# A change to a kernel

A Trainium2 kernel in Tile for eight cores. Each change is traced through the code before it is run; then its result is given, and at the end why.

## The inputs

From the reference program:

~~~python
D_MODEL = 1024
BATCH = 1
SEQ = 256
DEPTH = 2
CHUNK = 64
D_FF = 2816
MIX_W = 256
N_BRANCH = 4
S5_GROUPS = 16
S5_GROUP_CH = MIX_W // S5_GROUPS
S5_STATE = 64
POOL_WINDOWS = (2, 4, 8, 16)
POOL_GROUP_CH = MIX_W // len(POOL_WINDOWS)
RW_HEAD = 64
RW_HEADS = MIX_W // RW_HEAD
RW_W_RANK = 64
RW_A_RANK = 64
RW_G_RANK = 128
RW_GN_EPS = 64e-5
CONV_W = 3
NORM_EPS = 1e-6
SPLIT_POINTS = tuple(MIX_W * i for i in range(1, 9))
IN_WIDTH = 8 * MIX_W + N_BRANCH * D_MODEL
kernel_name = 'hybrid_gated_s5_pool_rwkv7_shortconv_macaron'
~~~

The reference program's inputs, by name, type and shape, before any split over the cores:

~~~text
x: bfloat16 [1, 256, 1024]
ffn1_norm: bfloat16 [2, 1024]
ffn1_w_gate: bfloat16 [2, 1024, 2816]
ffn1_w_up: bfloat16 [2, 1024, 2816]
ffn1_w_down: bfloat16 [2, 2816, 1024]
mix_norm: bfloat16 [2, 1024]
w_in: bfloat16 [2, 1024, 6144]
s5_lambda_re: bfloat16 [2, 16, 64]
s5_lambda_im: bfloat16 [2, 16, 64]
s5_log_dt: bfloat16 [2, 16]
s5_b_re: bfloat16 [2, 16, 64, 16]
s5_b_im: bfloat16 [2, 16, 64, 16]
s5_c_re: bfloat16 [2, 16, 16, 64]
s5_c_im: bfloat16 [2, 16, 16, 64]
s5_d: bfloat16 [2, 256]
s5_w_glu: bfloat16 [2, 256, 256]
pool_w: bfloat16 [2, 4, 64, 64]
pool_scale: bfloat16 [2, 256]
rwkv_mu_rkv: bfloat16 [2, 3, 256]
rwkv_mu_wag: bfloat16 [2, 3, 1024]
rwkv_w0: bfloat16 [2, 256]
rwkv_w1: bfloat16 [2, 1024, 64]
rwkv_w2: bfloat16 [2, 64, 256]
rwkv_a0: bfloat16 [2, 256]
rwkv_a1: bfloat16 [2, 1024, 64]
rwkv_a2: bfloat16 [2, 64, 256]
rwkv_g1: bfloat16 [2, 1024, 128]
rwkv_g2: bfloat16 [2, 128, 256]
rwkv_k_k: bfloat16 [2, 256]
rwkv_k_a: bfloat16 [2, 256]
rwkv_r_k: bfloat16 [2, 4, 64]
rwkv_ln_w: bfloat16 [2, 256]
rwkv_ln_b: bfloat16 [2, 256]
conv_w: bfloat16 [2, 3, 256]
w_branch: bfloat16 [2, 4, 256, 1024]
w_out: bfloat16 [2, 1024, 1024]
ffn2_norm: bfloat16 [2, 1024]
ffn2_w_gate: bfloat16 [2, 1024, 2816]
ffn2_w_up: bfloat16 [2, 1024, 2816]
ffn2_w_down: bfloat16 [2, 2816, 1024]
final_norm: bfloat16 [1024]
~~~

## The kernel

This version passes the check below. Parts that the changes do not touch are left out, as marked.

~~~python
import math
import numpy as np
import ml_dtypes
import concourse.bass as bass
from concourse import mybir
BF = mybir.dt.bfloat16
F32 = mybir.dt.float32
ACT = mybir.ActivationFunctionType
ALU = mybir.AluOpType
MULT, ADD, SUB, MAX = ALU.mult, ALU.add, ALU.subtract, ALU.max
D, S, F, L = 1024, 256, 2816, 2
FC = F // 8
KAPPA = 0.5 * math.exp(-0.5)
BIG = 2.0 ** 40
LNBIG = 40.0 * math.log(2.0)
MAGIC = 1.5 * 2.0 ** 23
def input_shard_spec():
    c8 = ("core_a", "core_b", "hbm")
    c4 = ("core_a", "core_b")
    return {
        "rwkv_w0": (None, c4), "rwkv_a0": (None, c4), "rwkv_k_k": (None, c4), "rwkv_k_a": (None, c4),
        "rwkv_r_k": (None, c4, None), "rwkv_mu_rkv": (None, None, c4),
# ... lines 23 to 33 left out
def _const_tables():
# ... lines 35 to 50 left out
    MA = [strict, incl, incl]
# ... lines 52 to 59 left out
def kernel(tc, ins, outs):
    nc = tc.nc
    out = outs[0]
    G = [list(range(8))]
    pin = [False]
    class Ordered:
        def __init__(self, eng):
            self.eng = eng
        def __getattr__(self, name):
            f = getattr(self.eng, name)
            if not callable(f):
                return f
            def call(*a, **k):
                r = f(*a, **k)
                if pin[0] and hasattr(r, "ins"):
                    tc.keep_in_program_order(r)
                return r
            return call
    V, A, P = Ordered(nc.vector), Ordered(nc.scalar), Ordered(nc.gpsimd)
    Y = Ordered(nc.sync)
    class T:
        @staticmethod
        def matmul(*a, **k):
            return tc.keep_in_program_order(nc.tensor.matmul(*a, **k))
        @staticmethod
        def transpose(*a, **k):
            return tc.keep_in_program_order(nc.tensor.transpose(*a, **k))
# ... lines 87 to 95 left out
    with ExitStack() as es:
# ... lines 97 to 103 left out
        def ps(shape=(128, 512), dt=F32, name="ps"):
            return pp.tile(list(shape), dt, tag="ps", name=name)
        def psb(shape=(128, 512), dt=F32, name="psb"):
            return pq_.tile(list(shape), dt, tag="psb", name=name)
        def wt(shape, dt, name):
            return kp.tile(list(shape), dt, tag=ALIAS.get(name, name), name=name)
        ALIAS = {"mt0": "lp"}
        rbuf = [xp.tile([128, 2, 8, 128], BF, name=f"rbuf{i}") for i in range(2)]
        hbuf = [xp.tile([128, 8, 256], BF, name=f"hbuf{i}") for i in range(2)]
        ybuf = [[xp.tile([128, 2, 256], BF, name=f"yb{l}_{g}") for g in range(4)] for l in range(L)]
        xr = cp.tile([32, 1024], BF, name="xr")
        Y.dma_start(out=xr[:], in_=ins["x"][0])
        ct = cp.tile([128, ct_np.shape[1] - 384], BF, name="ct")
        idt = cp.tile([128, 384], BF, name="idt")
        nc.scalar.dma_start(out=idt[:], in_=ct_d[:, 0:384])
        o = [0]
        def col(n):
            o[0] += n
            return ct[:, o[0] - n:o[0]]
# ... lines 123 to 128 left out
        MA = col(384).rearrange("p (a t) -> p a t", a=3)
        gr0 = cp.tile([16, 128], BF, name="gr0")
        Y.dma_start(out=gr0[:], in_=ins["ffn1_norm"].rearrange("l (k p) -> (l k) p", p=128))
        s5p = cp.tile([128, 3, 2], BF, name="s5p")
        gr_ = cp.tile([16, 128], BF, name="gr_")
        gr2 = cp.tile([24, 128], BF, name="gr2")
        mur = cp.tile([48, 128], BF, name="mur")
        SHARED = ("gw", "la", "lb", "stk", "rkv", "glu", "s5z", "s5b")
        def src8(src, n=8):
            return src.to_broadcast([1, n])
        def hold(dst, src):
            P.tensor_copy(dst, src)
        def load_mix_a(l, src):
            w = s5w[l]
            def mt(shape, dt, name):
                tag = name if name in SHARED else f"{name}{l}"
                return mp.tile(list(shape), dt, tag=tag, name=f"{name}{l}")
            win = ins["w_in"][l].rearrange("(k p) c -> p k c", p=128)
            rkv = mt([128, 8, 256], BF, "rkv")
            raw = mp.tile([128, 8, 256], BF, tag="lraw", name="lraw")
# ... lines 149 to 169 left out
            def prep_lb(j):
                a, b = ((0, 64), (64, 128), (128, 256))[j]
                V.tensor_tensor(lb[:, :, a:b], raw[:, :, a:b], muf[:, l, j, :].unsqueeze(2).to_broadcast([128, 8, b - a]), MULT)
            def prep_la():
                V.tensor_tensor(la[:], raw[:], lb[:], SUB)
# ... lines 175 to 185 left out
            def prep_sv():
                P.tensor_copy(svf[:], svb[:, :, l])
                P.tensor_scalar(svf[:, 1:2], svf[:, 1:2], 4.0, None, MULT)
                for j in range(3):
                    P.tensor_scalar(cd[:, j, :], ident[0:32, 0:32], svf[:, 2 + j:3 + j], 4.0, MULT, MULT)
                P.tensor_scalar(cd[:, 3, :], ident[0:32, 0:32], svf[:, 0:1], None, MULT)
# ... lines 192 to 195 left out
            def prep_pv():
                V.tensor_copy(pv[0:64, 0:8], pvb[:, :, l])
                V.tensor_scalar(pv[0:64, 8:10], pv[0:64, 0:2], 0.5, None, MULT)
                V.tensor_scalar(pv[0:64, 10:11], pv[0:64, 3:4], -0.5, 1.0, MULT, ADD)
                V.tensor_scalar(pv[0:64, 11:12], pv[0:64, 3:4], 0.5, None, MULT)
                V.tensor_scalar(pv[0:64, 12:15], pv[0:64, 5:8], -1.0, 1.0, MULT, ADD)
                V.tensor_copy(pv[64:128, 0:15], pv[0:64, 0:15])
                V.tensor_scalar(brk[:], blk2[:], pv[:, 4:5], None, MULT)
# ... lines 204 to 210 left out
        def load_mix_b(l, src):
            w = s5w[l]
            def mt(shape, dt, name):
                tag = name if name in SHARED else f"{name}{l}"
                return mp.tile(list(shape), dt, tag=tag, name=f"{name}{l}")
# ... lines 216 to 233 left out
            def prep_glu():
                for q in range(2):
                    for j in range(2):
                        P.tensor_copy(glp[:, q, j, :].rearrange("p (r i) -> p r i", r=8),
                                      glu[:, q, :].rearrange("p (r j i) -> p j r i", r=8, j=2)[:, j])
# ... lines 239 to 244 left out
        def load_s5(l, w):
            def mt(shape, dt, name):
                return mp.tile(list(shape), dt, tag=f"{name}{l}", name=f"{name}{l}")
            f = mt([128, 24], F32, "s5f")
            def c(k):
                return f[:, k:k + 1]
            def prep_a():
                V.tensor_copy(f[:, 0:3], s5p[:, :, l])
                A.activation(c(3), c(2), ACT.Exp)
                V.tensor_tensor(c(4), c(0), c(3), MULT)
                A.activation(c(5), c(4), ACT.Exp)
# ... lines 256 to 275 left out
            def prep_sin():
                A.activation(c(9), c(8), ACT.Sin, scale=2 * math.pi * (1 - 1e-7))
                A.activation(c(10), c(8), ACT.Sin, scale=math.pi)
            def prep_tab():
                A.activation(cs[:], ph[:], ACT.Sin, scale=2 * math.pi * (1 - 1e-7))
                V.reciprocal(c(14), c(13))
# ... lines 282 to 304 left out
            def prep_pe():
                pt = psb([32, 2, 128], BF, "pbt")
                for j in range(2):
                    T.transpose(pt[:, j, :], zb[:, j, :], ident)
                A.copy(bt[:], pt[:])
            def prep_ct():
                pt2 = psb([128, 2, 32], BF, "pct")
                for j in range(2):
                    T.transpose(pt2[:, j, :], s5c[:, j, l, :], ident[0:32, 0:32])
                A.copy(ctt[:, 0, :], pt2[:, 0, :])
                A.activation(ctt[:, 1:3, :], pt2[:], ACT.Copy, scale=-1.0)
# ... lines 316 to 319 left out
        def load_ffn(nm, l, src=None):
            g = wp.tile([128, 8, FC], BF, tag="wg", name="wg")
            u = wp.tile([128, 8, FC], BF, tag="wu", name="wu")
            d = wp.tile([128, 3, 1024], BF, tag="wd", name="wd")
# ... lines 324 to 336 left out
        def load_up(nm, l, u):
            wu = ins[nm + "_w_up"][l].rearrange("(k p) c -> p k c", p=128)
            for h in range(2):
                Y.dma_start(out=u[:, 4 * h:4 * h + 4], in_=wu[:, 4 * h:4 * h + 4])
        def load_down(nm, l, d):
            wd = ins[nm + "_w_down"][l]
            Y.dma_start(out=d[:, 0:2, :], in_=wd[0:256].rearrange("(k p) c -> p k c", p=128))
            Y.dma_start(out=d[0:96, 2, :], in_=wd[256:352])
        ones = cp.tile([128, 128], BF, name="ones")
        V.memset(ones[:], 1.0)
        mhalf = cp.tile([128, 2], F32, name="mhalf")
        V.memset(mhalf[:], -0.5)
        cst = cp.tile([128, 4], F32, name="cst")
# ... lines 350 to 352 left out
        dum = cp.tile([1, 2], F32, name="dum")
        o1f = cp.tile([128, 128], F32, name="o1f")
        V.memset(o1f[:], 1.0)
        shp = [cp.tile([128, 129], F32, name=f"shp{j}") for j in range(2)]
        shp2 = cp.tile([64, 257], F32, name="shp2")
# ... lines 358 to 360 left out
        cz = cp.tile([32, 258], BF, name="cz")
        V.memset(cz[:, 0:2], 0.0)
        cp2 = cp.tile([128, 129], F32, name="cp2")
        V.memset(cp2[:, 0:1], 0.0)
        blk2 = cp.tile([128, 2], BF, name="blk2")
# ... lines 366 to 368 left out
        fil = cp.tile([128, 512], BF, name="fil")
        V.memset(fil[:], 0.0)
        identf = cp.tile([128, 128], F32, name="identf")
        ffw = {0: load_ffn("ffn1", 0)}
        s5b = cp.tile([128, 2, 2, 16], BF, name="s5b")
        s5c = cp.tile([32, 2, 2, 128], BF, name="s5c")
        P.memset(s5c[:], 0.0)
        svb = cp.tile([32, 5, 2], BF, name="svb")
        gnf = cp.tile([128, 56], F32, name="gnf")
        muf = cp.tile([128, 2, 3, 8], BF, name="muf")
        pvb = cp.tile([64, 8, 2], BF, name="pvb")
        lnb = cp.tile([128, 2, 2, 64], BF, name="lnb")
        pwt = cp.tile([128, 2, 256], BF, name="pwt")
        h64 = head * 64
        pvr = cp.tile([32, 64], BF, name="pvr")
# ... lines 384 to 408 left out
        def load_small():
            for j, nm in enumerate(("s5_c_re", "s5_c_im")):
                for g in range(2):
                    Y.dma_start(out=s5c[16 * g:16 * g + 16, j, :, 64 * g:64 * g + 64], in_=ins[nm][:, g].rearrange("l h p -> h l p"))
            for k, off in ((0, mine0), (32, oth0)):
                for j, n in enumerate(("ln_w", "ln_b")):
                    Y.dma_start(out=lnb[:, j, :, k:k + 32], in_=ins["rwkv_" + n][:, bass.ds(off, 32)].unsqueeze(0).to_broadcast([128, 2, 32]))
            Y.dma_start(out=pwt[:], in_=pw_d[bass.ds(head, 1), :, :].rearrange("a (b p) t -> p (a b) t", p=128))
        xt = cp.tile([128, 8, 32], F32, name="xt")
        NSEM = 1 + 6 * 3 + L * 4
        all_out = [t[:] for t in rbuf + hbuf] + [t[:] for l in range(L) for t in ybuf[l]]
        with tc.collective(replica_groups=G, shared_outs=all_out, sems=NSEM) as cc:
            si = [0]
            hi = [0]
            def nsem():
                si[0] += 1
                return cc.sems[si[0] - 1]
            def gather(dst, src):
                s = nsem()
                inc = cc.remote_dma_broadcast_einops(dst[:], src[:], remote_sem=s, repeat="R p f -> S p R f")
                cc.wait_inc(s, inc, acquire=[dst[:]])
            def warm(lhsT, n):
                wps = psb([128, 512], F32, "wps")
                for _ in range(n):
                    T.matmul(wps[:], lhsT=lhsT, rhs=fil[:], start=True, stop=True)
            def preload(func, src):
                A.activation(dum[0:1, 0:1], src, func, scale=0.0, bias=cst[0:1, 2:3])
            def norm(gi, nxt):
# ... lines 437 to 452 left out
                hn = kp.tile([128, 8, 32], BF, tag="hn", name="hn")
                V.tensor_tensor(hn[:], xg[:], rs[:].unsqueeze(1).to_broadcast([128, 8, 32]), MULT)
                return hn
            def norm_gather(gi, nxt, mid=None, nw=6):
                hn = norm(gi, nxt)
                warm(hn[:, 0:4, :].rearrange("p k s -> p (k s)"), nw)
                hb = hbuf[hi[0] % 2]
                hi[0] += 1
                s = nsem()
                inc = cc.remote_dma_broadcast_einops(hb[:], hn[:].rearrange("p k s -> p (k s)"), remote_sem=s, repeat="R p f -> S p R f")
                if mid is not None:
                    mid(hn)
                cc.wait_inc(s, inc, acquire=[hb[:]])
                return hb
            ri = [0]
            def push_reduce(mm, scale, hooks=()):
# ... lines 469 to 471 left out
                for hh in range(2):
                    pt = kp.tile([128, 8, 4, 32], BF, tag=f"part{hh}", name=f"part{hh}")
# ... lines 474 to 495 left out
            def ffn(hb, wts, hooks):
# ... lines 497 to 500 left out
                for c, wi in ((0, 0), (1, 0), (0, 1), (1, 1), (2, 0), (2, 1)):
# ... lines 502 to 506 left out
                    if wi == 0:
                        sg = kp.tile([128, 256], F32, tag=f"sg{c}", name=f"sg{c}")
# ... lines 509 to 518 left out
                def mm(b):
                    if b >= 6:
                        pd = ps([128, 256], F32, f"pd{b}")
                        for c in range(2):
                            T.matmul(pd[:], lhsT=d[:, c, 128 * b:128 * b + 128], rhs=act[:, c, :], start=(c == 0), stop=False)
                    else:
                        pd = pds[b]
                    T.matmul(pd[:], lhsT=d[0:96, 2, 128 * b:128 * b + 128], rhs=act[0:96, 2, :], start=False, stop=True)
                    return pd[:]
                push_reduce(mm, 0.5, list(hooks.get("post", ())) + [lambda: preload(ACT.Sqrt, sg[0:1, 0:1])])
            def proj(dst, wt_, c0, m, hb, last=True):
                for k in range(8):
                    T.matmul(dst, lhsT=wt_[:, k, c0:c0 + m], rhs=hb[:, :, 32 * k:32 * k + 32], start=(k == 0), stop=(last and k == 7))
            def proj_shift(dst, wt_, c0, m, hb):
                d3 = dst.rearrange("p (r s) -> p r s", r=8)
                for k in range(8):
                    T.matmul(d3[:, :, 1:32], lhsT=wt_[:, k, c0:c0 + m], rhs=hb[:, :, 32 * k:32 * k + 31], start=False, stop=False)
                    T.matmul(d3[:, 1:8, 0:1], lhsT=wt_[:, k, c0:c0 + m], rhs=hb[:, 0:7, 32 * k + 31:32 * k + 32], start=False, stop=(k == 7))
            def bcast_y(l, g, src):
                s = nsem()
                dst = ybuf[l][g]
                inc = cc.remote_dma_broadcast_einops(dst[:], src[:], remote_sem=s, repeat="R (j i) f -> S (R i) j f", sizes={"j": 2})
                cc.wait_inc(s, inc, acquire=[dst[:]])
            def mixer(l, hb, w):
                pv = w["pv"]
                def pc(j, p=slice(0, 128)):
                    return pv[p, j:j + 1]
                H = (slice(0, 64), slice(64, 128))
                TQ = (slice(0, 128), slice(128, 256))
# ... lines 548 to 550 left out
                def defer(n, fn):
                    late.append([n, fn])
                def background():
# ... lines 554 to 560 left out
                    def e_stk():
                        A.copy(stks[:], pst[:])
# ... lines 563 to 571 left out
                    def e_bus():
                        A.copy(bus[:], pbu[:])
                        P.tensor_tensor(m[0][:], bus[:, 0, :], cos, MULT)
                        P.tensor_tensor(m[1][:], bus[:, 1, :], sin, MULT)
                        P.tensor_tensor(m[0][:], m[0][:], m[1][:], ADD)
                    def e_bus2():
                        P.tensor_tensor(m[2][:], bus[:, 1, :], cos, MULT)
                        P.tensor_tensor(m[3][:], bus[:, 0, :], sin, MULT)
                        P.tensor_tensor(m[2][:], m[2][:], m[3][:], SUB)
# ... lines 581 to 585 left out
                    def s5_r():
                        V.tensor_tensor_scan(gr[:], mg, m[0][:], 0.0, MULT, ADD)
                    def s5_i():
                        V.tensor_tensor_scan(gi[:], mg, m[2][:], 0.0, MULT, ADD)
                    def s5_n():
                        for j, (a_, b_) in enumerate(((gr, cos), (gr, sin), (gi, sin), (gi, cos))):
                            P.tensor_tensor(n[j][:], a_[:], b_, MULT)
# ... lines 593 to 599 left out
                    def e_pvu():
                        A.activation(shp2[:, 1:257], pvu[0:64, :], ACT.Copy, scale=pc(7, H[0]))
                        A.copy(ubs[:], pvu[64:128, :])
                        V.scalar_tensor_tensor(vv[:], pvu[0:64, :], pc(14, H[0]), shp2[:, 0:256], MULT, ADD)
# ... lines 604 to 607 left out
                    def s5_out():
                        pys = psb([32, 256], F32, "pys")
                        T.matmul(pys[:], lhsT=w["cd"][:, 3, :], rhs=ua[:], start=True, stop=False)
                        for j, k in enumerate((0, 2, 1, 2)):
                            T.matmul(pys[:], lhsT=w["ctt"][:, k, :], rhs=n[j][:], start=False, stop=(j == 3))
                        yq = wt([32, 256], F32, "yq")
                        ga = wt([32, 256], BF, "ga")
                        def g1():
                            A.activation(yq[:], pys[:], ACT.Square, scale=math.sqrt(0.044715))
                        def g1v():
                            V.scalar_tensor_tensor(yq[:], yq[:], 1.0, pys[:], ADD, MULT)
                        def g2():
                            A.activation(yq[:], yq[:], ACT.Tanh, scale=0.7978845608028654)
                            V.scalar_tensor_tensor(ga[:], yq[:], 1.0, pys[:], ADD, MULT)
                            bcast_y(l, 0, ga[:])
                        sv["g"] = [g1, g1v, g2]
                    sv["pys"] = s5_out
                    plg = psb([128, 256], F32, "plg")
                    d3 = plg[:].rearrange("p (r s) -> p r s", r=8)
# ... lines 627 to 642 left out
                    def gate(g):
                        pgt = psb([128, 256], F32, "pgt")
                        for k in range(8):
                            T.matmul(pgt[:], lhsT=w["gw"][:, k, 128 * g:128 * g + 128], rhs=hb[:, :, 32 * k:32 * k + 32], start=(k == 0), stop=(k == 7))
                            yield
                        defer(3, lambda: A.activation(gth[:, g, :], pgt[:], ACT.Tanh, scale=0.5))
# ... lines 649 to 659 left out
                    def e_yd():
                        V.tensor_tensor(yd[:], pcv[:], stks[64:96, :], MULT)
                        bcast_y(l, 3, yd[:])
# ... lines 663 to 676 left out
                    def e_yb():
                        A.activation(yb[:], pyb[:], ACT.Copy, scale=svf[:, 1:2])
                        bcast_y(l, 1, yb[:])
# ... lines 680 to 693 left out
                def conv_in():
                    V.tensor_tensor(cz[:, 2:258], sv["pst"][96:128, :], sv["stks"][32:64, :], MULT)
                bg = background()
                def fill(n):
                    for _ in range(n):
                        end = next(bg, "end") == "end"
                        for e in list(late):
                            e[0] -= 1
                            if e[0] <= 0:
                                late.remove(e)
                                e[1]()
                        if end and not late:
                            break
                prk = ps([128, 256], F32, "prk")
                plw = ps([128, 256], F32, "plw")
                def lerp(j, src, dt):
                    s_ = shp[j]
                    z = wt([128, 128], dt, f"rkvs{j}")
                    A.activation(s_[H[0], 1:129], src[:, 0:128], ACT.Copy, scale=pc(5 + j, H[0]))
                    A.activation(s_[H[1], 0:129], src[:, 127:256], ACT.Copy, scale=pc(5 + j, H[0]))
                    def fin():
                        for q in range(2):
                            V.scalar_tensor_tensor(z[H[q], :], src[:, TQ[q]], pc(12 + j, H[0]), s_[H[q], 0:128], MULT, ADD)
                    return z, fin
                lw = wt([128, 256], BF, "lw")
                def f_plw():
                    proj(plw[:], w["la"], 0, 128, hb, last=False)
                    proj_shift(plw[:], w["lb"], 0, 128, hb)
                def f_lw():
                    A.activation(lw[0:64], plw[0:64], ACT.Tanh)
                    A.copy(lw[64:128], plw[64:128])
# ... lines 725 to 731 left out
                f_lw()
                fill(3)
                psn = psb([128, 2], F32, "psn")
                T.matmul(psn[:], lhsT=k2[:], rhs=blk2[:], start=True, stop=True)
# ... lines 736 to 747 left out
                V.tensor_tensor_scan(cp2[:, 1:129], thw[:], o1f[:], 0.0, ADD, ADD)
                fill(2)
                pr2 = ps([128, 128], F32, "pr2b")
                T.matmul(pr2[:], lhsT=rb2[:].rearrange("p q c -> p (q c)"), rhs=identf[:], start=True, stop=True)
                fill(3)
                tha = wt([128, 128], F32, "tha")
                A.activation(tha[:], pz[1][:], ACT.Tanh, scale=0.5, bias=pc(9))
# ... lines 755 to 764 left out
                AR = wt([128, 2, 128], BF, "AR")
# ... lines 766 to 770 left out
                V.tensor_tensor(Bt[:], bb[:], en[:], MULT)
                fr()
                V.tensor_tensor(AR[:, 1, :], rr[:], ep[:, 1:129], MULT)
                kf = wt([128, 128], F32, "kf")
                A.activation(kf[:], tha[:], ACT.Identity, scale=pc(11), bias=pc(10))
                sv["e_stk"]()
                pN = []
                for q in range(2):
                    p_ = ps([128, 2, 128], F32, f"pN{q}")
                    T.matmul(p_[:, 0, :], lhsT=Bt[H[q]], rhs=AR[H[q], 0, :], start=True, stop=True)
                    T.matmul(p_[:, 1, :], lhsT=AR[H[q], 0, :], rhs=Bt[H[q]], start=True, stop=True)
                    pN.append(p_)
                fill(6)
                sv["e_bus"][0]()
                QQ = []
                for q in range(2):
                    t_ = wt([128, 2, 128], BF, f"QQ{q}")
                    V.tensor_tensor(t_[:], pN[q][:], m8tn, MULT)
                    QQ.append((t_[:, 1, :], t_[:, 0, :]))
                NTd = wt([128, 2, 128], BF, "NTd")
                for q in range(2):
                    V.tensor_tensor(NTd[:, q, :], pN[q][:, 0, :], strict, MULT)
                NL = {}
                def lvl(i, eng=V):
                    t_ = wt([128, 2, 128], BF, f"NL{i}")
                    eng.tensor_tensor(t_[:], NTd[:], lvm[i].unsqueeze(1).to_broadcast([128, 2, 128]), MULT)
                    NL[i] = t_
                lvl(0)
                k32 = wt([128, 128], F32, "k32")
                P.tensor_tensor(k32[:], kk_[:], kf[:], MULT)
                P.tensor_tensor(Kt[:], k32[:], en[:], MULT)
                sv["e_bus"][1]()
                def ar(q):
                    return AR[H[q]].rearrange("p a t -> p (a t)")
                def ev(q, dst, src):
                    if q == 0:
                        V.tensor_copy(dst, src)
                    else:
                        A.copy(dst, src)
                N2, Yq, N4, XX = [None] * 2, [None] * 2, [None] * 2, [None] * 2
                fill(4)
                for q in range(2):
                    n, nt = QQ[q]
                    pq = ps([128, 2, 128], F32, f"pq{q}")
                    T.matmul(pq[:, 0, :], lhsT=nt, rhs=n, start=True, stop=True)
                    T.matmul(pq[:, 1, :], lhsT=n, rhs=nt, start=True, stop=True)
                    N2[q] = wt([128, 2, 128], BF, f"N2{q}")
                    ev(q, N2[q][:], pq[:])
                conv_in()
                lvl(1)
                A128 = wt([128, 128], BF, "A128")
                V.tensor_tensor(A128[:], pN[1][:, 1, :], l128n, MULT)
                dcy = ep[0:64, 128:129]
                A.activation(Bt2[H[1]], Bt[H[0]], ACT.Copy, scale=dcy)
                sv["e_pvu"]()
                fill(3)
                for q in range(2):
                    n, nt = QQ[q]
                    py = ps([128, 2, 128], F32, f"py{q}")
                    T.matmul(py[:, 0, :], lhsT=ident, rhs=ident, start=True, stop=False)
                    T.matmul(py[:, 0, :], lhsT=nt, rhs=ident, start=False, stop=False)
                    T.matmul(py[:, 0, :], lhsT=ident, rhs=N2[q][:, 0, :], start=False, stop=False)
                    T.matmul(py[:, 0, :], lhsT=nt, rhs=N2[q][:, 0, :], start=False, stop=True)
                    T.matmul(py[:, 1, :], lhsT=ident, rhs=ident, start=True, stop=False)
                    T.matmul(py[:, 1, :], lhsT=n, rhs=ident, start=False, stop=False)
                    T.matmul(py[:, 1, :], lhsT=ident, rhs=N2[q][:, 1, :], start=False, stop=False)
                    T.matmul(py[:, 1, :], lhsT=N2[q][:, 0, :], rhs=nt, start=False, stop=True)
                    p4 = ps([128, 128], F32, f"p4{q}")
                    T.matmul(p4[:], lhsT=N2[q][:, 0, :], rhs=N2[q][:, 1, :], start=True, stop=True)
                    Yq[q] = wt([128, 2, 128], BF, f"Y{q}")
                    ev(q, Yq[q][:], py[:])
                    N4[q] = wt([128, 128], BF, f"N4{q}")
                    ev(q, N4[q][:], p4[:])
                sv["s5"][0]()
                fill(2)
                def merge(q, X, Pm, nm, need_x=True):
                    first = Pm is None
                    px = ps([128, 2, 128], F32, f"px{q}")
                    Xn = wt([128, 2, 128], BF, nm)
                    if need_x:
                        T.matmul(px[:, 0, :], lhsT=ident, rhs=X[:, 0, :], start=True, stop=False)
                        T.matmul(px[:, 0, :], lhsT=N4[q][:] if first else X[:, 1, :], rhs=X[:, 0, :] if first else Pm, start=False, stop=True)
                    T.matmul(px[:, 1, :], lhsT=ident, rhs=X[:, 1, :], start=True, stop=False)
                    T.matmul(px[:, 1, :], lhsT=X[:, 0, :] if first else Pm, rhs=N4[q][:] if first else X[:, 1, :], start=False, stop=True)
                    if need_x:
                        ev(q, Xn[:], px[:])
                    else:
                        ev(q, Xn[:, 1, :], px[:, 1, :])
                    return Xn
                for q in range(2):
                    XX[q] = merge(q, Yq[q], None, f"Xa{q}")
                fill(4)
                rk = wt([128, 128], BF, "rk")
                A.activation(Kt2[H[1]], Kt[H[0]], ACT.Copy, scale=dcy)
                def pairs_a():
                    p_ = psb([128, 3, 128], F32, "pka")
                    T.matmul(p_[:, 0:2, :], lhsT=Kt[H[0]], rhs=ar(0), start=True, stop=True)
                    T.matmul(p_[:, 2, :], lhsT=Bt[H[0]], rhs=AR[H[0], 1, :], start=True, stop=True)
                    t_ = wt([128, 3, 128], BF, "SA")
                    sv["SA"] = t_
                    sv["e_SA"] = lambda: V.tensor_tensor(t_[:], p_[:], MA, MULT)
                def pairs_b():
                    p_ = psb([128, 3, 128], F32, "pkb")
                    T.matmul(p_[:, 0:2, :], lhsT=Kt[H[1]], rhs=ar(1), start=True, stop=True)
                    T.matmul(p_[:, 2, :], lhsT=Bt[H[1]], rhs=AR[H[1], 1, :], start=True, stop=True)
                    t_ = wt([128, 3, 128], BF, "SB")
                    sv["SB"] = t_
                    sv["e_SB"] = lambda: V.tensor_tensor(t_[:], p_[:], MA, MULT)
                def pairs_c():
                    p_ = psb([128, 4, 128], F32, "pkc")
                    T.matmul(p_[:, 0:2, :], lhsT=Kt2[H[1]], rhs=ar(1), start=True, stop=True)
                    T.matmul(p_[:, 2, :], lhsT=Bt2[H[1]], rhs=AR[H[1], 1, :], start=True, stop=True)
                    T.matmul(p_[:, 3, :], lhsT=AR[H[1], 0, :], rhs=Bt2[H[1]], start=True, stop=True)
                    t_ = wt([128, 4, 128], BF, "SC")
                    sv["SC"] = t_
                    sv["e_SC"] = lambda: A.activation(t_[:], p_[:], ACT.Copy, scale=BIG)
                def rhs():
                    vt, SA, SB, SC = sv["vt"], sv["SA"], sv["SB"], sv["SC"]
                    p_ = ps([128, 2, 64], F32, "prhs")
                    T.matmul(p_[:, 0, :], lhsT=SA[:, 0, :], rhs=vt[:, 0, :], start=True, stop=True)
                    T.matmul(p_[:, 1, :], lhsT=SC[:, 0, :], rhs=vt[:, 0, :], start=True, stop=False)
                    T.matmul(p_[:, 1, :], lhsT=SB[:, 0, :], rhs=vt[:, 1, :], start=False, stop=True)
                    R = wt([128, 2, 64], BF, "RR")
                    A.copy(R[:], p_[:])
                    sv["R"] = R
                def bonus():
                    pbo = psb([128, 2], F32, "pbo")
                    T.matmul(pbo[:], lhsT=rk[:], rhs=w["brk"][:], start=True, stop=True)
                    bon = wt([128, 2], F32, "bon")
                    A.copy(bon[:], pbo[:])
                    bv = wt([128, 2, 64], F32, "bv")
                    vt = sv["vt"]
                    for q in range(2):
                        V.scalar_tensor_tensor(bv[:, q, :], vt[:, q, :], bon[:, q:q + 1], lnb[:, 1, l, :], MULT, ADD)
                    sv["bv"] = bv
                def bonus_g():
                    gsb, bv = sv["gsb"], sv["bv"]
                    pgb = wt([128, 2, 64], F32, "pgb")
                    lgw = wt([128, 2, 64], F32, "lgw")
                    P.tensor_tensor(lgw[:], gsb[:], lnb[:, 0, l, :].unsqueeze(1).to_broadcast([128, 2, 64]), MULT)
                    P.tensor_tensor(pgb[:], gsb[:], bv[:], MULT)
                    sv["pgb"], sv["lgw"] = pgb, lgw
                wb = w["wb"]
                wo = w["wo"]
                tmp = [wt([128, 256], F32, f"mt{j}") for j in (0, 1, 3)]
                m3 = wt([128, 256], BF, "m3")
                m2 = wt([128, 256], BF, "m2")
                def branch(g, dst, srcs, pool=psb):
                    pb = pool([128, 256], F32, "pbr")
                    for i, src in enumerate(srcs):
                        for q in range(2):
                            T.matmul(pb[:], lhsT=wb[:, g, q, :], rhs=src[:, q, :], start=(i + q == 0), stop=(i == len(srcs) - 1 and q == 1))
                    V.scalar_tensor_tensor(dst, gth[:, g, :], 1.0, pb[:], ADD, MULT)
                for i in range(3):
                    Pms = []
                    for q in range(2):
                        pm = ps([128, 128], F32, f"pm{q}")
                        T.matmul(pm[:], lhsT=NL[i][:, q, :], rhs=XX[q][:, 0, :], start=True, stop=True)
                        Pm = wt([128, 128], BF, f"Pm{q}{i % 2}")
                        ev(q, Pm[:], pm[:])
                        Pms.append(Pm)
                    if i == 1:
                        sv["e_SA"]()
                        sv["e_SC"]()
                    if i == 2:
                        sv["e_SB"]()
                        rhs()
                    fill(2)
                    for q in range(2):
                        XX[q] = merge(q, XX[q], Pms[q][:], f"X{'ba'[i % 2]}{q}", need_x=(i < 2))
                    if i == 0:
                        sv["s5"][1]()
                        sv["s5"][2]()
                        P.tensor_tensor(rk[:], rr[:], k32[:], MULT)
                        lvl(3, P)
                        w["prep_glu"]()
                        fill(2)
                        pairs_a()
                        pairs_c()
                    if i == 1:
                        lvl(2)
                        pairs_b()
                    fill(3)
                SA, SB, SC, R, vt = sv["SA"], sv["SB"], sv["SC"], sv["R"], sv["vt"]
                XT = [XX[q][:, 1, :] for q in range(2)]
                Ys, Us = [], []
                pys0 = ps([128, 64], F32, "pys0")
                T.matmul(pys0[:], lhsT=XT[0], rhs=R[:, 0, :], start=True, stop=True)
                pys1 = ps([128, 192], F32, "pys1")
                T.matmul(pys1[:, 0:64], lhsT=XT[1], rhs=R[:, 1, :], start=True, stop=True)
                T.matmul(pys1[:, 64:192], lhsT=XT[1], rhs=SC[:, 3, :], start=True, stop=True)
                for q, p_ in ((0, pys0), (1, pys1)):
                    y_ = wt([128, 64 + 128 * q], BF, f"Ys{q}")
                    ev(q, y_[:], p_[:])
                    Ys.append(y_)
                ph_ = ps([128, 128], F32, "phh")
                T.matmul(ph_[:], lhsT=ident, rhs=ident, start=True, stop=False)
                T.matmul(ph_[:], lhsT=A128[:], rhs=XT[1], start=False, stop=True)
                IH = wt([128, 128], BF, "IH")
                V.tensor_copy(IH[:], ph_[:])
                sv["pys"]()
                sv["g"][0]()
                Pm_ = []
                for q in range(2):
                    pm = ps([128, 64], F32, f"pms{q}")
                    T.matmul(pm[:], lhsT=NL[3][:, q, :], rhs=Ys[q][:, 0:64], start=True, stop=True)
                    Pm = wt([128, 64], BF, f"Ps{q}")
                    ev(q, Pm[:], pm[:])
                    Pm_.append(Pm)
                sv["g"][1]()
                fill(2)
                pwt_ = ps([128, 128], F32, "pwt_")
                T.matmul(pwt_[:], lhsT=Ys[1][:, 64:192], rhs=IH[:], start=True, stop=True)
                for q in range(2):
                    pu = ps([128, 64], F32, f"pu{q}")
                    T.matmul(pu[:], lhsT=ident, rhs=Ys[q][:, 0:64], start=True, stop=False)
                    T.matmul(pu[:], lhsT=XT[q], rhs=Pm_[q][:], start=False, stop=True)
                    u_ = wt([128, 64], BF, f"Us{q}")
                    ev(q, u_[:], pu[:])
                    Us.append(u_)
                WT = wt([128, 128], BF, "WT")
                A.copy(WT[:], pwt_[:])
                fill(3)
                U1 = Us[0]
                po = [ps([128, 64], F32, f"po{q}") for q in range(2)]
                T.matmul(po[0][:], lhsT=SA[:, 1, :], rhs=vt[:, 0, :], start=True, stop=False)
                T.matmul(po[0][:], lhsT=SA[:, 2, :], rhs=U1[:], start=False, stop=True)
                pu2 = ps([128, 64], F32, "pu2")
                T.matmul(pu2[:], lhsT=ident, rhs=Us[1][:], start=True, stop=False)
                T.matmul(pu2[:], lhsT=WT[:], rhs=U1[:], start=False, stop=True)
                U2 = wt([128, 64], BF, "U2")
                V.tensor_copy(U2[:], pu2[:])
                sv["g"][2]()
                bonus()
                bonus_g()
                T.matmul(po[1][:], lhsT=SC[:, 1, :], rhs=vt[:, 0, :], start=True, stop=False)
                T.matmul(po[1][:], lhsT=SB[:, 1, :], rhs=vt[:, 1, :], start=False, stop=False)
                T.matmul(po[1][:], lhsT=SC[:, 2, :], rhs=U1[:], start=False, stop=False)
                T.matmul(po[1][:], lhsT=SB[:, 2, :], rhs=U2[:], start=False, stop=True)
                yc = wt([32, 256], BF, "yc")
                pgb, lgw = sv["pgb"], sv["lgw"]
                bag = wt([128, 2, V.BN_AGGR_DIM], F32, "bag")
                for q in range(2):
                    bst = wt([128, V.BN_STATS_DIM], F32, f"bst{q}")
                    V.bn_stats(bst[:], po[q][:])
                    V.bn_aggr(bag[:, q, :], bst[:])
                V.tensor_scalar(bag[:, :, 1], bag[:, :, 1], 64e-5, None, ADD)
                rv = wt([128, 2], F32, "rv")
                P.tensor_tensor(rv[:], bag[:, :, 1], mhalf[:], ALU.pow)
                y1s = []
                for q in range(2):
                    y1 = wt([128, 64], F32, f"y1{q}")
                    V.scalar_tensor_tensor(y1[:], po[q][:], bag[:, q, 0:1], lgw[:, q, :], SUB, MULT)
                    y1s.append(y1)
                fill(5)
                branch(3, tmp[2][:], (ybuf[l][3],))
                fill(8)
                pgl = psb([128, 2, 256], F32, "pgl")
                ga8 = ybuf[l][0]
                for j in range(2):
                    for q in range(2):
                        T.matmul(pgl[:, j, :], lhsT=w["glu"][:, q, j, :], rhs=ga8[:, q, :], start=(q == 0), stop=(q == 1))
                tg = wt([128, 2, 256], F32, "tg")
                A.activation(tg[:], pgl[:], ACT.Tanh, scale=0.25)
                ya = wt([128, 2, 256], BF, "ya")
                P.tensor_tensor(ya[:, 0], tg[:, 0], ga8[:, 0], MULT)
                fill(3)
                pyt = [ps([32, 128], BF, f"pyt{q}") for q in range(2)]
                for q in range(2):
                    yt = wt([128, 64], BF, f"yt{q}")
                    V.scalar_tensor_tensor(yt[:], y1s[q][:], rv[:, q:q + 1], pgb[:, q, :], MULT, ADD)
                    T.transpose(pyt[q][:], yt[:, 0:32], ident)
                V.tensor_copy(yc[:, 0:128], pyt[0][:])
                V.tensor_copy(yc[:, 128:256], pyt[1][:])
                bcast_y(l, 2, yc[:])
                V.tensor_tensor(ya[:, 1], tg[:, 1], ga8[:, 1], MULT)
                branch(1, tmp[1][:], (ybuf[l][1],), ps)
                V.tensor_tensor(tmp[1][:], tmp[1][:], tmp[2][:], ADD)
                fill(5)
                branch(0, tmp[0][:], (ya, ga8), ps)
                fill(1000)
                preload(ACT.Sqrt, gth[0:1, 2, 0:1])
                V.tensor_tensor(m3[:], tmp[0][:], tmp[1][:], ADD)
                def m3_part(b):
                    pd = (ps if b not in (3, 4, 5) else psb)([128, 256], F32, f"pd{b}")
                    T.matmul(pd[:], lhsT=wo[:, 128 * b:128 * b + 128], rhs=m3[:], start=True, stop=False)
                    return pd
                branch(2, m2[:], (ybuf[l][2],), ps)
                pds = [m3_part(b) for b in range(6)]
                def mm(b):
                    pd = pds[b] if b < 6 else m3_part(b)
                    T.matmul(pd[:], lhsT=wo[:, 128 * b:128 * b + 128], rhs=m2[:], start=False, stop=True)
                    return pd[:]
                push_reduce(mm, 0.125)
            pin[0] = True
            preload(ACT.Sqrt, cst[0:1, 2:3])
            pxt = ps([128, 8, 32], BF, "pxt")
            for k in range(8):
                T.transpose(pxt[:, k, :], xr[:, 128 * k:128 * k + 128], ident[0:32, 0:32])
            V.tensor_copy(xt[:], pxt[:])
            pg0 = psb([128, 16], BF, "pg0")
            T.transpose(pg0[:], gr0[:], ident[0:16, 0:16])
            V.tensor_copy(gnf[:, 0:16], pg0[:])
            V.tensor_copy(identf[:], ident)
            ff = [("ffn1", 0), ("ffn2", 0), ("ffn1", 1), ("ffn2", 1)]
            GI = {(0, 0): 0, (0, 1): 8, (1, 0): 16, (1, 1): 24, (2, 0): 32, (2, 1): 40}
            def up0(hn):
                hold(ffw[0][1][0:1, 0:8:4, 0], src8(hn[0:1, 0, 0:1], 2))
                hold(ffw[0][2][0:1, 0:3:2, 0], src8(hn[0:1, 0, 0:1], 2))
                load_up("ffn1", 0, ffw[0][1])
                load_down("ffn1", 0, ffw[0][2])
            hb = norm_gather(GI[0, 0], ACT.Exp, up0, 5)
            s5w = [{}, {}]
            for l in range(L):
                load_s5(l, s5w[l])
                s5w[l]["s5a"]()
            preload(ACT.Silu, s5w[1]["mag"][0:1])
            def rows():
                pmu = ps([128, 48], BF, "pmu")
                T.transpose(pmu[:], mur[:], ident[0:48, 0:48])
                V.tensor_copy(muf[:].rearrange("p l j k -> p (l j k)"), pmu[:])
                pgt_ = ps([128, 16], BF, "pgn")
                T.transpose(pgt_[:], gr_[0:16, :], ident[0:16, 0:16])
                V.tensor_copy(gnf[:, 16:32], pgt_[:])
            def rows2():
                ppv = ps([64, 32], BF, "ppv")
                T.transpose(ppv[:], pvr[:], ident[0:32, 0:32])
                V.tensor_copy(pvb[:].rearrange("p j l -> p (j l)"), ppv[:, 0:16])
                V.tensor_copy(svb[:].rearrange("p j l -> p (j l)"), ppv[0:32, 16:26])
                pgt2 = ps([128, 24], BF, "pgn2")
                T.transpose(pgt2[:], gr2[:], ident[0:24, 0:24])
                V.tensor_copy(gnf[:, 32:56], pgt2[:])
            def h1(hb):
                return hb[0:1, 0, 0:1]
            for l in range(L):
                w = s5w[l]
                p1, psin, ptab, p2, ppe = w["s5"]
                if l > 0:
                    hb = norm_gather(GI[0, l], ACT.Silu)
                    load_mix_a(1, h1(hb))
                    p1()
                    lora = w["lora"]
                    ffn(hb, ffw[2 * l], {1: [psin, lora[0], lora[1]], 2: [ptab, p2], "post": [lora[2], lora[3], w["prep_pv"], w["prep_sv"]]})
                else:
                    load_mix_a(0, h1(hb))
                    Y.dma_start(out=ct[:], in_=ct_d[:, 384:])
                    p1()
                    lora = w["lora"]
                    ffn(hb, ffw[0], {1: [psin], "post": [ptab, p2, rows, lora[0]]})
                    lora[1]()
                hb = norm_gather(GI[1, l], ACT.Exp)
                ppe()
                if l == 0:
                    lora[2]()
                    lora[3]()
                    rows2()
                    w["prep_pv"]()
                    w["prep_sv"]()
                load_mix_b(l, h1(hb))
                j = 2 * l + 1
                ffw[j] = load_ffn(*ff[j], h1(hb))
                mixer(l, hb, w)
                hb = norm_gather(GI[2, l], ACT.Silu)
                if l == 0:
                    ffw[2] = load_ffn(*ff[2], h1(hb))
                ffn(hb, ffw[2 * l + 1], {})
            hn = norm(48, None)
            pof = ps([128, 2, 128], BF, "pof")
            for k in range(2):
                T.transpose(pof[:, k, :], hn[:, 4 * k:4 * k + 4, :].rearrange("p k s -> p (k s)"), ident)
            on = wt([128, 256], BF, "on")
            V.tensor_copy(on[:], pof[:].rearrange("p a b -> p (a b)"))
            gather(hbuf[hi[0] % 2], on)
            hb = hbuf[hi[0] % 2]
        ov = out[0].rearrange("(r s) (b a c) -> a b s r c", r=8, b=2, a=4)
        for a in range(4):
            for b in range(2):
                nc.sync.dma_start(out=ov[a, b], in_=hb[32 * a:32 * a + 32, :, 128 * b:128 * b + 128])
~~~

## The check

Each version is built for the chip and then run in the instruction-level simulator with its race detector on. The run must end, and the outputs must be finite and agree with the reference within bounds. A version can fail by a data race, a semaphore race, a deadlock, NaN or inf, wrong values, a read of memory that it has not written, or a refusal by the build. The simulator fills memory that was never written with NaN and refuses most reads of bytes that still belong to an earlier tile. Tile gives a tile its slot at its first write; tiles of one tag take their slots in the order in which the code first writes them, while other ready work may be reordered; a deadlock over slots is found when the kernel is built.

## Change 1, to the kernel above

~~~diff
--- before.py
+++ after.py
@@ -968,8 +968,6 @@
                 T.matmul(ph_[:], lhsT=A128[:], rhs=XT[1], start=False, stop=True)
                 IH = wt([128, 128], BF, "IH")
                 V.tensor_copy(IH[:], ph_[:])
-                sv["pys"]()
-                sv["g"][0]()
                 Pm_ = []
                 for q in range(2):
                     pm = ps([128, 64], F32, f"pms{q}")
@@ -977,8 +975,7 @@
                     Pm = wt([128, 64], BF, f"Ps{q}")
                     ev(q, Pm[:], pm[:])
                     Pm_.append(Pm)
-                sv["g"][1]()
-                fill(2)
+                sv["pys"]()
                 pwt_ = ps([128, 128], F32, "pwt_")
                 T.matmul(pwt_[:], lhsT=Ys[1][:, 64:192], rhs=IH[:], start=True, stop=True)
                 for q in range(2):
@@ -990,7 +987,9 @@
                     Us.append(u_)
                 WT = wt([128, 128], BF, "WT")
                 A.copy(WT[:], pwt_[:])
-                fill(3)
+                sv["g"][0]()
+                sv["g"][1]()
+                fill(5)
                 U1 = Us[0]
                 po = [ps([128, 64], F32, f"po{q}") for q in range(2)]
                 T.matmul(po[0][:], lhsT=SA[:, 1, :], rhs=vt[:, 0, :], start=True, stop=False)
~~~

### Trace

1. The hunks in order.
 - Hunk 1 removes `sv["pys"]()` and `sv["g"][0]()` from after `IH`. They touch a `psb` tile `pys`, plus `yq`.
 - Hunk 2 replaces `sv["g"][1]()` and `fill(2)` with `sv["pys"]()`, now between the `pms` loop and `pwt_`.
 - Hunk 3 replaces `fill(3)` after `WT` with `g[0]`, `g[1]`, `fill(5)`. These touch `yq`, `pys` and whatever the background steps touch.

2. Are names bound before use? `sv["g"] = [g1, g1v, g2]` is assigned inside `s5_out`, which `sv["pys"]()` calls. `g[0]`, `g[1]` and `g[2]` are all still called after it. `s5_out` itself reads `ua`, `w["cd"]`, `w["ctt"]` and `n[j]`. `n[j]` is written by `s5_n`; the merge iteration with `i == 0` calls `sv["s5"][1]()` and `[2]()`, and `sv["s5"][0]()` runs before that. The list's contents are left out, but every call of it precedes both the old and the new place, and nothing printed rewrites `n[j]` between. Closed: the move is only later, past the `pms` loop.

3. Is the `psb` slot order changed? Old sequence: `pys`, then `fill(2)`, then `fill(3)`, then `g[2]`, then `bonus` with `pbo`. New sequence: `pys`, then `fill(5)`, then `g[2]`, then `pbo`. The printed code that is crossed (`pm`, `pwt_`, `pu`) uses `ps`, a different pool. Each pass of `fill` makes one `next(bg)` and one decrement of every entry in `late`, so 2 + 3 passes equal 5. Only the early `break` could differ: with the generator ended and `late` empty, the old `fill(3)` would call `next` once more on an exhausted generator, which does nothing. Closed: `psb` first writes come in the same order, with the same five passes between `pys` and its last reader `g2`.

4. Can a slot wait close a cycle? `pys` needs the slot of an earlier `psb` tile. Take a `gate` tile `pgt`: its Tanh evacuation is queued by `defer(3, ...)`. The passes run before `pys` are unchanged (the last is the `fill(3)` of trip `i = 2`), so the same evacuations have been emitted when `pys` is first written. Inside the five passes, a background tile that needs a slot finds `pys` held until `g2` in both versions, and the pass index of every allocation is equal. `pys` is now written on PE after `pms1`; `pms` needs `Ys` and `NL[3]`, neither of which depends on `pys`. No backward edge appears.

5. Do the `ps` slots suffer? Printed order of that tag: `phh`, `pms0`, `pms1`, `pwt_`, `pu0`, `pu1`, `po0`, `po1`, `pu2`. It is unchanged. Evacuations `ev(q, Pm...)` and `ev(q, u_...)` for q = 1 and `A.copy(WT[:], pwt_[:])` now precede `g[0]` on ScalarE, so they are reached earlier in that stream. Would a background step that takes a `ps` tile shift the rotation? Parts of `background` are left out. The printed steps allocate through `psb`. This point rests on unseen lines and gives no printed fault.

6. Engine order for the moved pieces. `g1` on ScalarE reads `pys` and writes `yq`; `g1v` on VectorE reads `yq` and `pys` and rewrites `yq`; `g2` uses Tanh on ScalarE, then VectorE writes `ga`. The chain crosses engines, and Tile orders each pair from its accesses. In ScalarE program order `g1` comes after the `WT` copy, and in VectorE program order `g1v` comes after `u_` for q = 0. Neither earlier instruction waits on `yq`. One PSUM input per VectorE instruction holds: `yq` is SBUF, `pys` is PSUM, which satisfies the Trainium skill's PSUM limit.

7. Do accumulation groups mix? `pys` has one group, `start=True` on the first matmul and five matmuls in all, now emitted contiguously between `pms1` and `pwt_`. Live tiles hold separate banks, since PSUM tiles are padded to a bank. No other group opens in its bank.

8. Do the delayed two passes starve a reader? Between the old `fill(2)` place and the new `fill(5)`, the code reads `Ys`, `IH`, `XT`, `Pm_`, `NL[3]` and `pwt_`, none of which the background writes. `vt`, `SA`, `SB` and `SC` are fetched from `sv` before this region. `bonus_g` reads `sv["gsb"]` after all five passes, as before. `gth[:, 3]` is read by `branch(3, ...)` later still.

9. Semaphores: `nsem()` is consumed by `bcast_y` inside background steps and by `g2`. With the same five passes before `g2`, broadcasts take the same `cc.sems` entries in the same order, on every core. Each send still has its own `wait_inc`.

10. Weighing: no names, slots, semaphores or values change; only the interleaving with the `pms`/`pu` chain does. The riskiest new access is `pys` being held across `fill(5)` in one stretch. It is closed by 2 + 3 passes having separated `pys` from `g[2]` before. The forecast is a pass, with small doubt from the unseen background lines.

Verdict before the run: it passes the check (chance of passing: 94 in 100).

### Result

The version passed the check.

## Why change 1 passed

A near version read memory that it had not written, or went out of bounds:

~~~text
concourse.bass_interp.WorkerFailure: Worker process crashed during simulation: 1 (exit code 1), 2 (exit code 1), 3 (exit code 1), 4 (exit code 1), 5 (exit code 1), 6 (exit code 1), 7 (exit code 1), 8 (exit code 1)
Worker 1 raised RuntimeError: Attempt to read data for sbuf tensor gsb_1059 (id: 196) accessed memory that's uninitialized
(The other workers' errors are in this exception's `raised`, and on stderr.)
~~~

From that version to this one:

~~~diff
--- before.py
+++ after.py
@@ -990,5 +990,5 @@
                 sv["g"][0]()
                 sv["g"][1]()
-                fill(3)
+                fill(5)
                 U1 = Us[0]
                 po = [ps([128, 64], F32, f"po{q}") for q in range(2)]
~~~

What could most easily have broken is the number of `fill` passes made before `bonus_g()` reads `gsb`. Each pass advances the background generator once and decrements every entry in `late`, so a tile that a background step or its deferred call writes exists only after enough passes. This change deletes `fill(2)` after `sv["g"][1]()` and turns the `fill(3)` after `WT` into `fill(5)`. Two plus three is five, so the passes made before `bonus()` and `bonus_g()` are as many as in the kernel above.

The near version differs only in keeping `fill(3)` at that place, two passes short. Its run stopped on `sbuf tensor gsb_1059`, "accessed memory that's uninitialized". `bonus_g` has the printed reads of it: `gsb, bv = sv["gsb"], sv["bv"]`, then `P.tensor_tensor(lgw[:], gsb[:], ...)` and `P.tensor_tensor(pgb[:], gsb[:], bv[:], MULT)`. The name was already in `sv`, since no KeyError came, but the write had not been emitted; likely it is a deferred call due in one of the two missing passes. The line that writes `gsb` is left out.

The rule comes from the code of `fill` and the message: a read traced before its writer gets no dependency on it. The moved `pys`, `g[0]` and `g[1]` keep their order relative to each other and to `g[2]`.

On a chip. No chip run of this version is shown, and a pass in the simulator leaves that open.

The trace in hindsight. The forecast was right. Step 3 decided it by recounting 2 + 3 = 5 passes, and step 8 tied the count to the reader: "`bonus_g` reads `sv["gsb"]` after all five passes, as before." The near run confirms that three of them are too few for this read. Two details are false, though neither changes the verdict. Step 5 lists `po0`, `po1`, `pu2`, which is the order of the `tile()` calls; a slot is taken at the first write, and `pu2` is first written before `po1`, in both versions. Step 8 counts `NL[3]` among the reads between the old `fill(2)` place and the new `fill(5)`, but its last read there is in the `pms` loop, which comes before both.

Steps 2, 4, 5 and 8 lean on left-out parts of `background` and, in step 2, on the contents of `sv["s5"]`. Step 5 left open whether a background step takes a `ps` tile; the passing build and run settle that no slot deadlock arises in this version. Step 10 named `pys` held across `fill(5)` as the riskiest access; the near run shows that the pass count before `gsb` is read was the more fragile point, which step 8 had covered.

To carry over. When `fill` calls that advance a background generator and its deferred calls are moved or merged, add up the passes before each foreground read of a tile that the background writes, such as `gsb` in `bonus_g`, and compare the sum with the earlier version.
